# A change to a kernel

A Trainium2 kernel in raw Bass. Each change is traced through the code before it is run; then its result is given, and at the end why.

## The inputs

From the reference program:

~~~python
D_MODEL = 1024
BATCH = 1
SEQ = 512
DEPTH = 1
DEC_BATCH = 8
DEC_SEQ = 1
PAST_LEN = 2048
PAGE_SIZE = 128
HEAD_DIM = D_MODEL // 16
NSA_HEADS = 8
NSA_KV_HEADS = 2
NSA_GROUP = NSA_HEADS // NSA_KV_HEADS
MLSTM_HEADS = 4
POOL_GROUPS = 4
NSA_W = NSA_HEADS * HEAD_DIM
KV_W = NSA_KV_HEADS * HEAD_DIM
MLSTM_W = MLSTM_HEADS * HEAD_DIM
POOL_W = POOL_GROUPS * HEAD_DIM
MIX_W = NSA_W + MLSTM_W + POOL_W
IN_SPLITS = (NSA_W, 6 * KV_W, 3 * NSA_HEADS, 3 * MLSTM_W, 2 * MLSTM_HEADS, MLSTM_W, POOL_W)
IN_W = NSA_W + 6 * KV_W + 3 * NSA_HEADS + 3 * MLSTM_W + 2 * MLSTM_HEADS + MLSTM_W + POOL_W
CMP_STRIDE = 16
CMP_LEN = 2 * CMP_STRIDE
SLC_BLOCK = 64
SLC_RATIO = SLC_BLOCK // CMP_STRIDE
N_SEL = 16
WINDOW = 512
Q_BLOCK = 128
MLSTM_CHUNK = 64
POOL_WINDOWS = (2, 4, 8, 16)
POOL_STATE = 15
D_FF = 2816
FFN_CONV = 3
RMS_EPS = 1e-6
NEG = -1e30
FORCE = 1e6
kernel_name = 'hybrid_nsa_mlstm_pool_decoder_step'
~~~

The reference program's inputs, by name, type and shape:

~~~text
x_prompt: float32 [1, 512, 1024]
x_sample: float32 [8, 1, 1024]
cache_k: float32 [1, 160, 128, 2, 2, 64]
cache_v: float32 [1, 160, 128, 2, 2, 64]
cache_win_k: float32 [1, 8, 512, 2, 64]
cache_win_v: float32 [1, 8, 512, 2, 64]
state_mlstm_C: float32 [1, 8, 4, 64, 64]
state_mlstm_n: float32 [1, 8, 4, 64]
state_mlstm_m: float32 [1, 8, 4]
state_pool: float32 [1, 8, 15, 256]
state_ffn_conv: float32 [1, 8, 2, 5632]
page_table: int32 [8, 16]
c_prompt: float32 [1, 1024]
c_sample: float32 [8, 1024]
norm1_g: float32 [1, 1024]
norm2_g: float32 [1, 1024]
ada_w: float32 [1, 1024, 6144]
ada_b: float32 [1, 6144]
w_in: float32 [1, 1024, 2592]
nsa_cmp_pos: float32 [1, 2, 32, 64]
nsa_cmp_w: float32 [1, 2, 64, 64]
nsa_cmp_b: float32 [1, 2, 64]
mlstm_gate_b: float32 [1, 8]
pool_w: float32 [1, 4, 64, 64]
pool_scale: float32 [1, 256]
w_out: float32 [1, 1024, 1024]
ffn_w_up: float32 [1, 1024, 5632]
ffn_conv_w: float32 [1, 3, 5632]
ffn_conv_b: float32 [1, 5632]
ffn_w_down: float32 [1, 2816, 1024]
final_g: float32 [1024]
~~~

## The kernel

This version passes the check below. Parts that the changes do not touch are left out, as marked.

~~~python
from contextlib import ExitStack
import numpy as np
import concourse.bass as bass
from concourse import mybir
F32 = mybir.dt.float32
F32R = mybir.dt.float32r
I32 = mybir.dt.int32
ALU = mybir.AluOpType
ACT = mybir.ActivationFunctionType
AX = mybir.AxisListType.X
P = 128
D = 1024
KD = D // P
S = 512
NB = 8
T = S + NB
ST = S // P
HD = 64
G = 4
NH = 8
PAGE = 128
NPG = 16
NPHYS = 160
HALF = NPG // 2
NCB = 127
NCP = S // 16 - 1
NSB = 33
# ... lines 28 to 30 left out
SCALE = HD ** -0.5
# ... lines 32 to 34 left out
N_IN = 21
N_FM = 17
TH = T // 2
# ... lines 38 to 42 left out
def _layout(parts):
    at, out = 0, {}
# ... lines 45 to 48 left out
PAR, NPAR = _layout([("g1", 8), ("g2", 8), ("gf", 8), ("ada_b", 48), ("conv_w", 132), ("conv_b", 44), ("pool_s", 2),
                     ("wpos", 64), ("bk", 1), ("gate_b", 1), ("igb", 1), ("fgb", 1), ("c", 72),
                     ("cw", 256), ("bv", 128), ("pw", 256), ("mn", 64), ("mm", 1)])
CON, NCON = _layout([("ident", 128), ("ones", 128), ("mean", 128), ("cq", 128), ("ct", 128), ("cadd", 124), ("cmul", 124),
                     ("rw", 2), ("rcnt", 32), ("grp", 64), ("newm", 8)])
HOT = 4 * P
# ... lines 55 to 58 left out
    for half in range(2):
# ... lines 60 to 64 left out
N_A = 16 + N_IN
# ... lines 66 to 84 left out
PLACE = places()
BEFORE = [max((o for o in range(g) if PLACE[o] == PLACE[g]), default=None) for g in range(NSLOT)]
def events(first, last):
    soft = {1: "prompt_exp", 4: "cmp_exp", 6: "imp", 7: "win_exp", 13: "slc_exp", 16: "flip", 19: "ln", 21: "gates_exp"}
    out, pend = [], []
    for n in range(first, last):
        kind, t, _ = PART1[n]
# ... lines 92 to 109 left out
def trunk_kernel(nc, xT, wst, par_d, con_d, hot_d, ltri_d, pt_d, cacheA, cacheV, winK, winV, mC, mst, plst, ffst,
                 o_y, o_fm, o_vn, o_st, o_snv, o_wk, o_wv, o_C, o_m, o_pool, o_sC, o_sn, o_sm, o_spool, o_ffp, o_ffs):
    with ExitStack() as ctx:
        def sb(name, shape, dt=F32):
            return ctx.enter_context(nc.sbuf_tensor(name, shape, dt))
        def sem(name):
            return ctx.enter_context(nc.semaphore(name))
        base = -(-nc.sbuf_base // 32) * 32
        arena = sb("arena", [P, 30210])
        def at(name, col, shape, dt=F32):
            return nc.alloc_sbuf_tensor_at(name, shape, dt, offset=base + 4 * col)
        mix = arena[:, 0:4160].rearrange("p (k n) -> p k n", k=KD)
        hR = at("hR", 4160, [P, 2, KD, T], F32R)
        fR = at("fR", 12480, [P, 2, FH, T], F32R)
        big = arena[:, 12480:27464]
        pT = big[:, 0:17 * T].rearrange("p (t n) -> p t n", t=17)
# ... lines 126 to 128 left out
        kwin = big[:, 17 * T:17 * T + NB * S].rearrange("p (b n) -> p b n", b=NB)
        vpages = big[:, 17 * T:17 * T + 2 * NPG * P].rearrange("p (s j n) -> p s j n", s=2, j=NPG)
# ... lines 131 to 138 left out
        mod = sb("mod", [P, 48, 9])
        sc = sb("sc", [P, KD, 9])
        sc2 = sb("sc2", [P, KD, 9])
        ab = sb("ab", [P, KD, 9])
        sq = sb("sq", [P, 2, T])
        rstd = sb("rstd", [P, T])
        t8 = sb("t8", [P, NB])
        qs = sb("qs", [P, NB, NH])
# ... lines 147 to 156 left out
        tmp, poolA, poolB, sst, modn = lay(0, [1024, 256, 256, 2176, 256])
# ... lines 158 to 164 left out
        KEEP = 4160
        ctmp, kN, wj, dt_, wk, hN, r36, mro, hot = lay(KEEP, [1024, 1024, 1280, 1024, 256, 1024, 512, 512, HOT])
        mrow = arena[:, KEEP + 7168:KEEP + 8192].rearrange("p (a n) -> p a n", a=2)
        kN = kN.rearrange("p (t i n) -> p t i n", t=2, i=ST)
        dt_ = dt_.rearrange("p (a n) -> p a n", a=2)
        wj = (wj, arena[:, 0:1280])
        wk = [v.rearrange("p (j n) -> p j n", j=ST) for v in (wk, arena[:, 1280:1536])]
        hN = hN.rearrange("p (i n) -> p i n", i=ST)
        lfo, zro, bro = sq[:, 0, 0:S], sq[:, 1, 0:S], rstd[:, 0:S]
        pr, prT = lay(KEEP, [2048, 2048])
        pc, md = lay(KEEP + 5120 - 32 * NCP, [32 * NCP, 1024])
# ... lines 176 to 178 left out
        pc = pc.rearrange("p (u n) -> p u n", n=NCP)
# ... lines 180 to 182 left out
        swin, ptS = lay(12480 + 17 * T + NB * S, [520, (NPG + ST + 3) * 64])
        rank, simp, sel = lay(0, [NSB * NSB, 136, 4 * 34])
        sel = sel[0:64, :].rearrange("p (a n) -> p a n", a=4)
        ltri, tie = arena[:, 3120:4144], arena[:, KEEP + 7168:KEEP + 8192]
        so8, vwin = lay(KEEP + 6144, [D, 2 * S])
        vwin = vwin.rearrange("p (s c n) -> p s c n", s=2, c=ST)
# ... lines 189 to 196 left out
        kct = sb("kct", [P, P])
# ... lines 198 to 217 left out
        ps = ctx.enter_context(nc.psum_tensor("ps", [P, 8, 512], F32))
        def con_(name, a=0, b=None, rows=P):
            at, n = CON[name]
            return con[0:rows, at + a:at + (n if b is None else b)]
        def par_(name, a=0, b=None, lo=0, hi=P):
            at, n = PAR[name]
            return par[lo:hi, at + a:at + (n if b is None else b)]
        ident = con_("ident")
        hr = [slice(0, HD), slice(HD, P)]
# ... lines 227 to 230 left out
        hi_ready, lo_ready = sem("hi_ready"), sem("lo_ready")
        slot_done = sem("slot_done")
        item_done = sem("item_done")
        tokens_done, tokens_evac = sem("tokens_done"), sem("tokens_evac")
        turn_done, turn_evac = sem("turn_done"), sem("turn_evac")
        h_hi, h_lo, hs_hi = sem("h_hi"), sem("h_lo"), sem("hs_hi")
        hot_landed, ltri_landed = sem("hot_landed"), sem("ltri_landed")
# ... lines 238 to 241 left out
        vcache_landed = [sem(f"vcache_landed{i}") for i in range(2)]
        win_landed, vwin_landed = sem("win_landed"), [sem(f"vwin_landed{i}") for i in range(2)]
        vmul_ready, vmul_used = sem("vmul_ready"), sem("vmul_used")
        rec_landed = sem("rec_landed")
# ... lines 246 to 254 stand in the diff
        comp_done, pooled_ready = sem("comp_done"), sem("pooled_ready")
        blocks_done, blocks_evac = sem("blocks_done"), sem("blocks_evac")
        cmp_scored, cmp_evac, sst_moved = sem("cmp_scored"), sem("cmp_evac"), sem("sst_moved")
        kn_T, sn_T, g_T, kn_evac, sn_evac, g_exp = (sem("kn_T"), sem("sn_T"), sem("g_T"), sem("kn_evac"),
                                                    sem("sn_evac"), sem("g_exp"))
        az_ready, ln_ready, rows_ready, r_T, rt_evac = (sem("az_ready"), sem("ln_ready"), sem("rows_ready"), sem("r_T"),
                                                        sem("rt_evac"))
# ... lines 262 to 265 left out
        num_done, num_evac, hT_done, emo_ready, mmix_ready = (sem("num_done"), sem("num_evac"), sem("hT_done"),
                                                              sem("emo_ready"), sem("mmix_ready"))
# ... lines 268 to 271 left out
        csc_done, pcx_ready, pcx_exp, pc_ready = sem("csc_done"), sem("pcx_ready"), sem("pcx_exp"), sem("pc_ready")
# ... lines 273 to 275 left out
        snew_done, wsc_done, wsc_evac, sgate_moved, sg_exp = (sem("snew_done"), sem("wsc_done"), sem("wsc_evac"),
                                                                       sem("sgate_moved"), sem("sg_exp"))
        w_moved = [sem(f"w_moved{i}") for i in range(4)]
# ... lines 279 to 290 left out
        def raw_slot(g):
            kind, i = PLACE[g]
            return raw[:, i] if kind == "raw" else (early if kind == "early" else extra)[i].rearrange("p (k n) -> p k n", k=KD)
        def landed(g):
            kind, i = PLACE[g]
# ... lines 296 to 298 left out
        def windows_moved(eng):
            for done in w_moved:
                eng.wait_ge(done, 16 * NB // 4)
# ... lines 302 to 304 left out
        UNITS = [(hh, i) for hh in range(NH) for i in range(ST)]
        OFF = [0, 512, 896, 1152]
        block = ctx.enter_context(nc.Block())
        @block.sync
        def _(sp):
# ... lines 310 to 317 left out
            def page_numbers(i):
                sp.load(page_regs, ptt[0:1, i * HALF:(i + 1) * HALF])
                return [sp.snap(reg, min_val=0, max_val=NPHYS - 1) for reg in page_regs]
# ... lines 321 to 334 left out
            half = 0
# ... lines 336 to 342 left out
            for b in range(0, NB, 4):
                sp.dma_start(kwin[:, b:b + 4, :], winK[:, b:b + 4, :]).then_inc(win_landed, 16)
            sp.wait_ge(evac_act, N_A)
# ... lines 346 to 348 left out
            sp.dma_start(zs[:, :, :, 0:15], plst).then_inc(rec_landed, 16)
# ... lines 350 to 366 stand in the diff
                    sp.dma_start(smr[r, 0:128].rearrange("p (t d) -> p t d", t=2),
                                 sn[0:8, 0:512].rearrange("p (t h d) -> p t h d", t=2, h=4)[:, :, hh, :]).then_inc(rows_moved, 16)
                    sp.dma_start(smr[r, 128:144], sn[0:8, 512 + hh * 64 + e * 16:512 + hh * 64 + e * 16 + 16])\
# ... lines 370 to 375 stand in the diff
            sp.dma_start(o_st, sT[:, :, :]).then_inc(early_out, 16)
            sp.dma_start(o_snv, sn[0:NB, 7 * P:9 * P]).then_inc(early_out, 16)
            sp.dma_start(o_pool, pT[:, T_PU:T_PU + 2, S - 15:S]).then_inc(early_out, 16)
            sp.wait_ge(mmix_ready, 1)
# ... lines 380 to 396 left out
            sp.dma_start(o_wv, winV).then_inc(state_out, 16)
# ... lines 398 to 404 left out
            sp.wait_ge(h_hi, 2 * KD)
# ... lines 406 to 427 left out
        def _(pool):
            G = nc.gpsimd
# ... lines 430 to 443 left out
            def link(ins):
                chain[0] += 1
                ins.then_inc(pool_step, 1)
                pool.wait_ge(pool_step, chain[0])
            def pool_heads():
                for t in range(2):
# ... lines 450 to 452 left out
                    lo, cur = 0, 0
# ... lines 454 to 477 left out
            half = 1
            for i, g in enumerate(SPLIT):
                if i == N_IN:
                    pool.wait_ge(con_landed, 16)
                    pool.wait_ge(rec_landed, 32)
                    pool.wait_ge(mmix_ready, 1)
                    pool_heads()
                if i == 3 or (7 <= i < N_IN):
                    value_products(half)
                    half += 1
                pool.wait_ge(hi_ready, i + 1)
                nc.gpsimd.tensor_tensor(wR[:, i % 2, 1, :, :], raw[:, g % RAW, :, :], wR[:, i % 2, 0, :, :].bitcast(F32),
                                        ALU.subtract).then_inc(lo_ready, 1)
# ... lines 491 to 500 stand in the diff
                a = 2 * (n % 2)
                if kind == "ada":
                    raw_wait(pe, n)
                    for k in range(KD):
                        last = mm(ps[0:9, a, 0:P], sc[:, k, :], raw_slot(n)[:, k, :], start=(k == 0), stop=(k == KD - 1))
                    last.then_inc(slot_done, 1)
                    return
                for j in range(chunks):
# ... lines 509 to 512 left out
                    if (kind, t) in (("in", 0), ("out", 0), ("up", 0)):
                        v = ("in", "out", "up").index(kind)
                        pe.wait_ge(h_hi, v * KD + j + 1)
                        pe.wait_ge(h_lo, v * KD + j + 1)
                    if kind in ("down0", "down1") and t == 0:
                        pe.wait_ge(f_lo, FH * (kind == "down1") + j + 1)
                    src = fR if kind[:4] == "down" else hR
                    for q, (wp, hp) in enumerate(PASSES):
                        for half in range(2):
                            last = mm(ps[:, a + half, 0:TH], wR[:, i % 2, wp, k, :], src[:, hp, j, half * TH:(half + 1) * TH],
# ... lines 523 to 525 left out
                    elif j == chunks - 1:
                        last.then_inc(item_done, 1)
# ... lines 528 to 534 stand in the diff
                if ev[0] == "lin":
                    n = ev[1]
                    if n >= 2:
                        pe.wait_ge(evac_act, n - 1)
                        if n - 2 in TOKEN_ITEMS:
# ... lines 540 to 545 stand in the diff
                    pe.wait_ge(evac_act, n + 1)
                    if count["turn"] >= 2:
                        pe.wait_ge(turn_evac, count["turn"] - 1)
                    nc.tensor.transpose(ps[:, 2 * (n % 2) + 1, 0:9], turned(n, count["turn"]), ident[0:9, 0:9]).then_inc(turn_done, 1)
                    count["turn"] += 1
                elif ev[0] == "tokens":
# ... lines 552 to 556 left out
                    nc.tensor.transpose(ps[0:NB, 2 * (n % 2) + 1, 0:P], v[:, S:T], ident).then_inc(tokens_done, 1)
                elif ev[0] == "slc":
                    _, b, s = ev
                    pe.wait_ge(cache_landed[s], 16 * HALF * (b + 1))
# ... lines 561 to 564 left out
                    for j in range(2):
                        last = mm(ps[0:NH, 6 + j, :].rearrange("p (j n) -> p j n", j=4), qs[:, b, :],
                                  pages[:, s, 4 * j:4 * j + 4, P:2 * P], start=True, stop=True)
                    last.then_inc(slc_scored, 1)
                elif ev == ("soft", "imp"):
# ... lines 570 to 576 stand in the diff
                                            ident[0:64, 0:64])
                    for c in range(ST):
                        nc.tensor.transpose(ps[:, 6, c * 64:(c + 1) * 64], swin[0:64, c * P:(c + 1) * P], ident[0:64, 0:64])
                    nc.tensor.transpose(ps[0:NCB, 7, 0:64], scm[:, 0:NCB], ident[0:64, 0:64])
                    nc.tensor.transpose(ps[0:NB, 7, 64:128], sall[:, NPG * P:NPG * P + NB], ident[0:64, 0:64])
                    nc.tensor.transpose(ps[0:NB, 7, 128:192], swin[0:64, S:S + NB], ident[0:64, 0:64]).then_inc(spT_done, 1)
                elif ev[0] == "blocks":
                    b = ev[1]
                    pe.wait_ge(pooled_ready, b + 1)
                    if b:
                        pe.wait_ge(blocks_evac, b)
                        pe.wait_ge(cmp_evac, b)
# ... lines 589 to 592 left out
                elif ev[0] == "cmp":
                    b = ev[1]
                    pe.wait_ge(blocks_evac, b + 1)
                    mm(ps[0:NH, 4, 0:NCB], qs[:, b, :], kct[:, 0:NCB], start=True, stop=True).then_inc(cmp_scored, 1)
            for ev in EVENTS_A:
                step(ev)
            pe.wait_ge(evac_act, N_A)
# ... lines 600 to 602 left out
            pe.wait_ge(cmp_evac, NB)
# ... lines 604 to 608 left out
            for c, t in enumerate([T_MQ, T_MQ + 1, T_MK, T_MK + 1, T_G]):
                last = nc.tensor.transpose(ps[0:NB, c // 4, (c % 4) * P:(c % 4 + 1) * P], sT[:, t, :], ident)
            last.then_inc(sn_T, 1)
            for i in range(ST):
                last = nc.tensor.transpose(ps[:, 3, i * P:(i + 1) * P], pT[:, T_G, i * P:(i + 1) * P], ident)
            last.then_inc(g_T, 1)
            pe.wait_ge(pooled_ready, NB + 1)
# ... lines 616 to 626 stand in the diff
                last = nc.tensor.transpose(ps[:, 0, i * 36:(i + 1) * 36], r36[0:36, i * P:(i + 1) * P], ident[0:36, 0:36])
            last.then_inc(r_T, 1)
            pe.wait_ge(kn_evac, 1)
# ... lines 630 to 636 stand in the diff
                if hh:
                    pe.wait_ge(bc_evac, hh)
                mm(ps[:, 7, :], hot[0:4, hh * P:(hh + 1) * P], mro[0:4, :], start=True, stop=True).then_inc(bc_done, 1)
            def head_sums(hh, part):
# ... lines 641 to 644 left out
                for i in ((0, 1), (2,), (3,), ())[part]:
                    for j in range(i + 1):
                        at = OFF[j] + (i - j) * P
                        mm(ps[:, 6, i * 65:i * 65 + 65], wj[hh % 2][:, at:at + P], vm[:, j, hh, :], start=(j == 0), stop=(j == i))
                if part == 3:
                    for j in range(ST):
# ... lines 651 to 657 stand in the diff
                    rows, t = hr[hh % 2], hh // 2
                    if q >= 2:
                        pe.wait_ge(w_done, q - 1)
                    mm(ps[:, 4 + q % 2, 0:S - j * P], pT[rows, T_MK + t, j * P:(j + 1) * P], pT[rows, T_MQ + t, j * P:S],
# ... lines 662 to 680 stand in the diff
            pe.wait_ge(turn_evac, 48)
            pe.wait_ge(spT_evac, 1)
            pe.wait_ge(pool_ready, 1)
            for t in range(2):
                mm(ps[:, 4 + t, :], par_("pw", t * P, (t + 1) * P), md[:, t, :], start=True, stop=True)
                last = mm(ps[:, 6, t * NB:(t + 1) * NB], par_("pw", t * P, (t + 1) * P), mds[:, t, :], start=True, stop=True)
# ... lines 687 to 691 left out
            def scores(u):
                hh, i = UNITS[u]
                rows, n = hr[hh // G], (i + 1) * P
# ... lines 695 to 700 left out
            def flip(u):
# ... lines 702 to 712 left out
                nc.tensor.transpose(ps[0:NCP, 6, 0:P], pc[:, u, 0:NCP], ident).then_inc(t_done, 1)
            def values(u):
                hh, i = UNITS[u]
                rows = hr[hh // G]
# ... lines 717 to 727 left out
                mm(out, vcp[0:NCP, rows], pcT[0:NCP, u % 2, :], start=False, stop=True).then_inc(pv_done, 1)
            def sample_values(b):
                pe.wait_ge(vcache_landed[b % 2], 16 * NPG * (b // 2 + 1))
                pe.wait_ge(vwin_landed[b % 2], 16 * (b // 2 + 1))
# ... lines 732 to 748 left out
            for b in range(NB):
                last = nc.tensor.transpose(ps[:, 6, b * 8:(b + 1) * 8], so8[0:NH, b * P:(b + 1) * P], ident[0:NH, 0:NH])
            last.then_inc(soT_done, 1)
            pe.wait_ge(mix_ready, 1)
            for m, (kind, t, _) in enumerate(PART2):
# ... lines 754 to 768 stand in the diff
            chain = [0]
            def link(ins):
                chain[0] += 1
                ins.then_inc(act_step, 1)
                act.wait_ge(act_step, chain[0])
# ... lines 774 to 782 stand in the diff
                if i >= 2:
                    act.wait_ge(slot_done, SPLIT[i - 2] + 1)
                A(wR[:, i % 2, 0, :, :], raw[:, g % RAW, :, :], ACT.Identity).then_inc(hi_ready, 1)
            def normed(n, shift):
                act.wait_ge(h_sample, n + 1)
# ... lines 788 to 797 stand in the diff
                act.wait_ge(x_landed, 16 * KD)
                squares(0, k)
            act.wait_ge(var_ready, 1)
            A(rstd[:, :], rstd[:, :], ACT.Sqrt).then_inc(root_ready, 1)
            count = {"slc": 0, "ada": 0, "turn": 0}
            def step(ev):
                if ev[0] == "turn":
                    act.wait_ge(turn_done, count["turn"] + 1)
                    t = PART1[ev[1]][1]
                    A(mod[:, t, :], ps[:, 2 * (ev[1] % 2) + 1, 0:9], ACT.Identity, bias=par_("ada_b", t, t + 1)).then_inc(turn_evac, 1)
# ... lines 808 to 813 left out
                if ev[0] == "lin":
                    n = ev[1]
                    kind, t, _ = PART1[n]
# ... lines 817 to 819 left out
                    if kind == "ada":
# ... lines 821 to 824 left out
                        A(turned(n, count["ada"]), ps[0:9, 2 * (n % 2), 0:P], ACT.Identity).then_inc(evac_act, 1)
                        count["ada"] += 1
                        return
                    scale = SCALE if T_MK <= t < T_MK + 2 else 1.0
                    two = ps[:, 2 * (n % 2):2 * (n % 2) + 2, 0:TH]
                    if t < N_FM:
                        A(sT[:, t, :], two[:, 1, TH - NB:TH], ACT.Identity, scale=scale)
                        A(pT[:, t, :].rearrange("p (a n) -> p a n", a=2), two, ACT.Identity, scale=scale).then_inc(evac_act, 1)
# ... lines 833 to 836 left out
                    if t == 3:
                        act.wait_ge(evac_act, n + 1)
                        act.wait_ge(memset_done, 2)
                        for hh in range(NH):
                            rows = hr[hh // G]
# ... lines 842 to 858 left out
                elif ev[0] == "slc":
# ... lines 860 to 864 left out
                    for j in range(2):
                        at = (2 * s + j) * 512
# ... lines 867 to 872 left out
                elif ev[0] == "cmp":
# ... lines 874 to 878 left out
                    act.dma_start(sall[8 * b:8 * b + 8, 0:2048], sst[0:NH, 0:2048]).then_inc(sst_moved, 16)
                    act.dma_start(scm[8 * b:8 * b + 8, 0:NCB], sst[0:NH, 2048:2048 + NCB]).then_inc(sst_moved, 16)
                elif ev == ("soft", "prompt_exp"):
                    act.wait_ge(pcx_ready, 1)
                    A(pc[:, :, 0:NCP], pc[:, :, 0:NCP], ACT.Exp, scale=SCALE).then_inc(pcx_exp, 1)
                elif ev == ("soft", "cmp_exp"):
                    act.wait_ge(sgate_moved, 16 * NB)
                    A(sg[:, 0:3], sg[:, 0:3], ACT.Exp, scale=-1.0).then_inc(sg_exp, 1)
                    act.wait_ge(sx_in, 1)
                    A(scm[:, 0:NCB], scm[:, 0:NCB], ACT.Exp, bias=ssx[:, 1:2], scale=SCALE, accum_out=ssx[:, 2:3]).then_inc(sx_out, 1)
                elif ev == ("soft", "win_exp"):
                    act.wait_ge(sx_in, 2)
                    A(swin[0:64, 0:T], swin[0:64, 0:T], ACT.Exp, bias=ssx[:, 4:5], scale=SCALE, accum_out=ssx[:, 5:6]).then_inc(sx_out, 1)
                elif ev == ("soft", "slc_exp"):
                    act.wait_ge(sx_in, 3)
                    A(sall[:, :], sall[:, :], ACT.Exp, bias=ssx[:, 7:8], scale=SCALE, accum_out=ssx[:, 8:9]).then_inc(sx_out, 1)
                elif ev == ("soft", "ln"):
                    act.wait_ge(saz_ready, 1)
                    link(A(mv[:, 4:5], mv[:, 4:5], ACT.Exp, scale=-1.0))
                    A(mv[:, 4:5], mv[:, 4:5], ACT.Ln, bias=1.0).then_inc(sln_ready, 1)
# ... lines 899 to 910 left out
            A(sn[0:NB, 0:512], ps[0:NB, 0, :], ACT.Identity)
            last = A(sn[0:NB, 6 * P:7 * P], ps[0:NB, 1, 0:P], ACT.Identity)
            last.then_inc(sn_evac, 1)
# ... lines 914 to 932 stand in the diff
            A(enm[:, :, :], r4[:, :, 32:36], ACT.Exp, scale=-1.0).then_inc(rt_evac, 1)
            act.wait_ge(rt_evac, 1)
            for q in range(16):
# ... lines 936 to 938 left out
                for head in ([0] if q == 0 else [hh + 1] if j == 2 and hh < 3 else []):
                    act.wait_ge(bc_done, head + 1)
                    A(mrow[:, head % 2, :], ps[:, 7, :], ACT.Identity).then_inc(bc_evac, 1)
                if q == 0:
                    act.wait_ge(dmask_done, 1)
                last = A(dt_[:, q % 2, 0:P], dt_[:, q % 2, 0:P], ACT.Exp, bias=rT[:, j, hh:hh + 1])
# ... lines 945 to 950 stand in the diff
            act.wait_ge(mmix_ready, 1)
            for g in range(N_A + RAW, N_A + RAW + EXTRA):
# ... lines 953 to 958 left out
            for u in range(NU + 1):
                if u < NU:
# ... lines 961 to 964 left out
                    for r in range(2):
                        last = A(pr[:, u % 2, r, 0:(i + 1) * P], ps[:, 2 * (u % 2) + r, 0:(i + 1) * P], ACT.Exp,
                                 bias=nmx[:, u % 2, r:r + 1], scale=SCALE, accum_out=sm[:, u % 2, r:r + 1])
                    last.then_inc(p_exp, 1)
                if u >= 1:
# ... lines 970 to 974 left out
                    A(prT[:, v % 2, 0, 0:n], ps[:, 4, 0:n], ACT.Identity).then_inc(pt_act, 1)
            N2 = len(PART1)
            for k in range(KD):
                if k == 0:
                    act.wait_ge(mix_ready, 1)
                A(hR[:, 0, k, :], mix[:, k, :], ACT.Identity).then_inc(h_hi, 1)
            nhi = N_IN + 2
            for m, (kind, t, _) in enumerate(PART2):
# ... lines 983 to 991 left out
                if kind == "out":
                    act.wait_ge(x_ready, t + 1)
                    squares(1, t)
                    if t == KD - 1:
                        act.wait_ge(var_ready, 2)
                        A(rstd[:, :], rstd[:, :], ACT.Sqrt).then_inc(root_ready, 1)
                        normed(1, 24)
                elif kind == "up":
# ... lines 1000 to 1007 left out
                    A(yab[:, b, :], zb[:, b, 2:T + 2], ACT.Identity, bias=par_("conv_b", t, t + 1),
                      scale=par_("conv_w", 3 * t + 2, 3 * t + 3)).then_inc(y_ready, 1)
# ... lines 1010 to 1014 left out
                    else:
# ... lines 1016 to 1018 left out
                        A(fR[:, 0, j % FH, :], yab[:, 1, :], ACT.Identity).then_inc(f_hi, 1)
# ... lines 1020 to 1023 left out
            A(rstd[:, :], rstd[:, :], ACT.Sqrt).then_inc(root_ready, 1)
        @block.vector
        def _(dve):
            V = nc.vector
            chain = [0]
            def link(ins):
                chain[0] += 1
# ... lines 1031 to 1040 stand in the diff
                link(V.tensor_tensor(sc2[:, :, 0:NB], x[:, :, S:T], rstd[:, S:T].unsqueeze(1).broadcast_to([P, KD, NB]), ALU.mult))
                link(V.tensor_tensor(sc2[:, :, 0:NB], sc2[:, :, 0:NB], ab[:, :, 1:9], ALU.mult))
# ... lines 1043 to 1055 stand in the diff
                b, s = h // 2, h % 2
                dve.wait_ge(cache_landed[s], 16 * HALF * (b + 1))
                for w, dst in enumerate((poolA, poolB)):
                    ww = par_("wpos", 16 * w, 16 * w + 16).unsqueeze(1).unsqueeze(1).broadcast_to([P, HALF, 8, 16])
                    link(V.tensor_tensor(tmp.rearrange("p (a n j) -> p a n j", a=HALF, j=16),
# ... lines 1061 to 1077 left out
            V.tensor_tensor(sc[:, :, :], sc2[:, :, :], par_("c").rearrange("p (k n) -> p k n", k=KD), ALU.mult).then_inc(silu_ready, 1)
# ... lines 1079 to 1088 left out
                V.tensor_tensor(pooled[:, :, 0:NCB], poolA[:, :, 0:NCB], poolB[:, :, 1:NCB + 1], ALU.add).then_inc(pooled_ready, 1)
                dve.wait_ge(pooled_ready, b + 1)
# ... lines 1091 to 1096 stand in the diff
            link(V.memset(r36[0:36, :], 0.0))
            link(V.memset(zro[0:4, :], 0.0))
            link(V.tensor_scalar(r36[0:4, :], pT[0:4, T_G, 0:S], par_("gate_b", hi=4), None, ALU.add))
            link(V.tensor_scalar(bro[0:4, :], pT[32:36, T_G, 0:S], par_("gate_b", lo=32, hi=36), None, ALU.add))
# ... lines 1101 to 1109 left out
            dve.wait_ge(rt_evac, 1)
# ... lines 1111 to 1127 left out
            for q in range(17):
                if q < 16:
# ... lines 1130 to 1138 left out
                    V.tensor_scalar(wk[hh % 2][:, j, :], kN[:, hh // 2, j, (hh % 2) * HD:(hh % 2 + 1) * HD],
                                    dt_[:, q % 2, n - 1:n], None, ALU.mult).then_inc(w_done, 1)
# ... lines 1141 to 1145 left out
            dve.wait_ge(emo_ready, 1)
            link(V.tensor_scalar(dt_[:, :, :], dt_[:, :, :], 1.0, None, ALU.add))
# ... lines 1148 to 1163 stand in the diff
            dve.wait_ge(pcx_exp, 1)
            for half in range(2):
                p4 = pc[:, 16 * half:16 * half + 16, :].rearrange("p (a i) n -> p a i n", a=4)[:, :, :, 0:NCP]
                mmul = con_("cmul").rearrange("p (i n) -> p i n", i=ST).unsqueeze(1).broadcast_to([P, 4, ST, NCP])
                link(V.tensor_tensor(p4, p4, mmul, ALU.mult))
# ... lines 1169 to 1234 left out
            link(V.tensor_tensor(mv[:, 2:3], mv[:, 1:2], par_("mm"), ALU.add))
# ... lines 1236 to 1273 left out
            for u in range(NU + 2):
# ... lines 1275 to 1300 left out
                if u >= 2:
                    hh, i = UNITS[u - 2]
                    rows = hr[hh // G]
# ... lines 1304 to 1308 left out
                    V.tensor_copy(mix[rows, hh % G, i * P:(i + 1) * P], ps[rows, 7, 0:P]).then_inc(o_evac, 1)
            dve.wait_ge(soT_done, 1)
            for hh in range(NH):
                rows = hr[hh // G]
                last = V.tensor_copy(mix[rows, hh % G, S:T], ps[rows, 6, 0:64].rearrange("p (b r) -> p b r", b=NB)[:, :, hh])
            last.then_inc(mix_ready, 1)
            for k in range(KD):
                dve.wait_ge(h_hi, KD + k + 1)
                V.tensor_tensor(hR[:, 1, k, :], mix[:, k, :], hR[:, 0, k, :].bitcast(F32), ALU.subtract).then_inc(h_lo, 1)
            def residual(m, gate, done):
                kind, t, _ = PART2[m]
# ... lines 1320 to 1332 left out
                    link(last)
# ... lines 1334 to 1340 stand in the diff
                        dve.wait_ge(ffst_landed, 16)
# ... lines 1342 to 1344 left out
                elif kind == "up":
# ... lines 1346 to 1360 left out
                    else:
# ... lines 1362 to 1364 left out
                        V.tensor_tensor(fR[:, 1, j % FH, :], y, fR[:, 0, j % FH, :].bitcast(F32), ALU.subtract).then_inc(f_lo, 1)
                        dve.wait_ge(f_lo, j + 1)
# ... lines 1367 to 1372 stand in the diff
                    .then_inc(out_ready, 1)
def _constants():
    c = np.zeros((P, NCON), np.float32)
    def put(name, a, rows=P):
        at, n = CON[name]
# ... lines 1378 to 1397 left out
def _stream(w):
# ... lines 1399 to 1405 left out
    rows = np.concatenate([w_out[:512].reshape(2, G, HD, D).transpose(1, 0, 2, 3).reshape(512, D), w_out[512:]])
# ... lines 1407 to 1410 left out
def _params(w):
    p = np.zeros((P, NPAR), np.float32)
    def put(name, a, rows=slice(0, P)):
        at, n = PAR[name]
# ... lines 1415 to 1445 left out
    put("mm", np.tile(np.asarray(w["state_mlstm_m"])[0].T.reshape(32, 1), (4, 1)))
    return p
def kernel(**w):
# ... lines 1449 to 1455 left out
    ins = {
# ... lines 1457 to 1461 left out
        "ltri": np.tile(np.tril(np.ones((NSB - 1, NSB - 1), np.float32)).reshape(1, -1), (64, 1)),
# ... lines 1463 to 1509 left out
~~~

## The check

Each version is built for the chip and then run in the instruction-level simulator with its race detector on. The run must end, and the outputs must be finite and agree with the reference within bounds. A version can fail by a data race, a semaphore race, a deadlock, NaN or inf, wrong values, a read of memory that it has not written, or a refusal by the build. The simulator fills memory that was never written with NaN and refuses most reads of bytes that still belong to an earlier tile. The race detector takes semaphore waits and drains, with what follows from them, as order. Queue order serves between TensorE's matmuls and transposes, except in the row-tile case below; on another engine it does not order a compute instruction's write after an earlier compute instruction's read, whatever the distance. It also counts as data races, when nothing orders them, two engines on one PSUM bank and 32-partition quadrant, reads included; two matmuls from different row tiles of one tiling mode into one bank and quadrant; and two Pool instructions in which different Q7 cores both read or both write the same 16 partitions, the cores being counted from each operand's start partition. A wait on an engine's compute instruction covers its earlier compute instructions. Most reads of SBUF or PSUM bytes last written under another tensor's name are refused, padding included.

## Change 1, to the kernel above

~~~diff
--- before.py
+++ after.py
@@ -246,9 +246,10 @@
         ffst_landed = sem("ffst_landed")
         memset_done = sem("memset_done")
         early_out, state_out, end_out = sem("early_out"), sem("state_out"), sem("end_out")
+        sum_ready, total_done = sem("sum_ready"), sem("total_done")
         sq_ready, sq_used, var_ready, root_ready = sem("sq_ready"), sem("sq_used"), sem("var_ready"), sem("root_ready")
         silu_exp, silu_ready = sem("silu_exp"), sem("silu_ready")
-        xn_ready, h_prompt, h_sample = sem("xn_ready"), sem("h_prompt"), sem("h_sample")
+        xn_ready, h_sample = sem("xn_ready"), sem("h_sample")
         evac_act, evac_dve = sem("evac_act"), sem("evac_dve")
         qs_ready = sem("qs_ready")
         slc_scored, slc_evac = sem("slc_scored"), sem("slc_evac")
@@ -350,17 +351,6 @@
             for b in range(NB):
                 sp.dma_start(sg[b * 8:b * 8 + 8, 0:3], sn[b:b + 1, 768 + 64:768 + 88].rearrange("p (h r) -> p h r", h=8))\
                   .then_inc(sgate_moved, 16)
-            windows_moved(sp)
-            sp.dma_start(ltri[0:64, :], ltri_d).then_inc(ltri_landed, 16)
-            def load_values(b):
-                for half in range(2):
-                    for j, pg in enumerate(page_numbers(2 * b + half)):
-                        sp.dma_start(vpages[:, b % 2, half * HALF + j, :],
-                                     cacheV[bass.ds(pg, 1), :, :].rearrange("a p n -> (a p) n")).then_inc(vcache_landed[b % 2], 16)
-            def load_window(b):
-                sp.dma_start(vwin[:, b % 2], winV[:, b]).then_inc(vwin_landed[b % 2], 16)
-            sp.wait_ge(wsc_done, NB)
-            load_values(0)
             for e in range(4):
                 for hh in range(4):
                     r = slice(e * 32 + hh * 8, e * 32 + hh * 8 + 8)
@@ -370,6 +360,17 @@
                       .then_inc(rows_moved, 16)
                     sp.dma_start(smr[r, 144:146], sn[0:8, 768 + hh:768 + hh + 33:32], allow_slow_non_contiguous=True)\
                       .then_inc(rows_moved, 16)
+            def load_values(b):
+                for half in range(2):
+                    for j, pg in enumerate(page_numbers(2 * b + half)):
+                        sp.dma_start(vpages[:, b % 2, half * HALF + j, :],
+                                     cacheV[bass.ds(pg, 1), :, :].rearrange("a p n -> (a p) n")).then_inc(vcache_landed[b % 2], 16)
+            def load_window(b):
+                sp.dma_start(vwin[:, b % 2], winV[:, b]).then_inc(vwin_landed[b % 2], 16)
+            windows_moved(sp)
+            sp.dma_start(ltri[0:64, :], ltri_d).then_inc(ltri_landed, 16)
+            sp.wait_ge(wsc_done, NB)
+            load_values(0)
             load_values(1)
             sp.dma_start(o_fm, pT[:, T_KC:T_MK, 0:S]).then_inc(early_out, 16)
             sp.dma_start(o_vn, vn[:, :, :]).then_inc(early_out, 16)
@@ -491,10 +492,14 @@
         @block.tensor
         def _(pe):
             mm = nc.tensor.matmul
-            def norm_sum(n, k):
-                pe.wait_ge(sq_ready, n * KD + k + 1)
+            def norm_sum(k):
+                pe.wait_ge(sq_ready, k + 1)
                 mm(ps[:, 4, 0:TH], con_("mean"), sq[:, k % 2, 0:TH], start=(k == 0), stop=(k == KD - 1))
                 mm(ps[:, 5, 0:TH], con_("mean"), sq[:, k % 2, TH:T], start=(k == 0), stop=(k == KD - 1)).then_inc(sq_used, 1)
+            def norm_total(n):
+                pe.wait_ge(sum_ready, n * (KD - 1))
+                mm(ps[:, 4, 0:TH], con_("mean"), rstd[:, 0:TH], start=True, stop=True)
+                mm(ps[:, 5, 0:TH], con_("mean"), rstd[:, TH:T], start=True, stop=True).then_inc(total_done, 1)
             PASSES = [(0, 0), (0, 1), (1, 0)]
             def product(n):
                 kind, t, chunks = ITEMS[n]
@@ -528,7 +533,7 @@
             pe.wait_ge(con_landed, 16)
             pe.wait_ge(par_landed, 16)
             for k in range(KD):
-                norm_sum(0, k)
+                norm_sum(k)
             pe.wait_ge(silu_ready, 1)
             count = {"slc": 0, "turn": 0}
             def step(ev):
@@ -540,6 +545,8 @@
                             pe.wait_ge(tokens_evac, TOKEN_ITEMS.index(n - 2) + 1)
                         if PART1[n - 2][0] == "ada" and PART1[n][0] == "in":
                             pe.wait_ge(turn_evac, sum(i[0] == "ada" for i in PART1[:n - 1]))
+                    if n == N_A + 1:
+                        pe.wait_ge(pcx_ready, 1)
                     product(n)
                 elif ev[0] == "turn":
                     n = ev[1]
@@ -570,7 +577,7 @@
                     pe.wait_ge(imp_in, 1)
                     mm(ps[0:64, 7, 0:NCB], con_("grp", rows=64), scm[:, 0:NCB], start=True, stop=True).then_inc(imp_done, 1)
                 elif ev == ("soft", "flip"):
-                    pe.wait_ge(pcx_ready, 1)
+                    pe.wait_ge(mmix_ready, 1)
                     pe.wait_ge(sp_ready, 1)
                     for c in range(NPG):
                         nc.tensor.transpose(ps[:, 4 + c // 8, (c % 8) * 64:(c % 8 + 1) * 64], sall[:, c * P:(c + 1) * P],
@@ -616,11 +623,6 @@
             mm(ps[:, 6, 0:NCP], par_("cw", 0, P), pooled[:, 0, 0:NCP], start=True, stop=True)
             mm(ps[0:NCP, 6, P:2 * P], pooled[:, 1, 0:NCP], par_("cw", P, 2 * P), start=True, stop=False)
             mm(ps[0:NCP, 6, P:2 * P], con_("ones", 0, NCP, 1), par_("bv", hi=1), start=False, stop=True).then_inc(blocks_done, 1)
-            pe.wait_ge(win_landed, 32)
-            for b in range(NB):
-                if b >= 2:
-                    pe.wait_ge(wsc_evac, b - 1)
-                mm(ps[0:NH, (7, 2)[b % 2], :], qs[:, b, :], kwin[:, b, :], start=True, stop=True).then_inc(wsc_done, 1)
             pe.wait_ge(rows_ready, 1)
             pe.wait_ge(sn_evac, 1)
             for i in range(ST):
@@ -630,7 +632,6 @@
             pe.wait_ge(g_exp, 1)
             pe.wait_ge(blocks_evac, NB + 1)
             pe.wait_ge(hot_landed, 16)
-            pe.wait_ge(wsc_evac, NB)
             mm(ps[0:64, 6, 384:384 + NB], qs[:, :, :], sT[:, T_KS, :], start=True, stop=True)
             mm(ps[0:64, 6, 384 + NB:384 + 2 * NB], qs[:, :, :], sT[:, T_KW, :], start=True, stop=True).then_inc(snew_done, 1)
             def row_broadcast(hh):
@@ -651,7 +652,21 @@
                         last = mm(ps[0:HD, 3, hh * 65:hh * 65 + 65], wk[hh % 2][:, j, :], vm[:, j, hh, :], start=(j == 0),
                                   stop=(j == ST - 1))
                     last.then_inc(num_done, 1)
+            def window_scores(b):
+                if b == 0:
+                    pe.wait_ge(win_landed, 32)
+                else:
+                    pe.wait_ge(wsc_evac, b)
+                mm(ps[0:NH, 2, :], qs[:, b, :], kwin[:, b, :], start=True, stop=True).then_inc(wsc_done, 1)
+            def block_scores(c):
+                r, i = c // ST, c % ST
+                at = (c % 8) * 2 * NCP
+                last = mm(ps[:, r // 2, at:at + 2 * NCP], pT[:, r, i * P:(i + 1) * P], kct[:, 64:64 + 2 * NCP],
+                          start=True, stop=True)
+                if c == 4 * ST - 1:
+                    last.then_inc(csc_done, 1)
             row_broadcast(0)
+            pe.wait_ge(rt_evac, 1)
             for q in range(21):
                 if q < 16:
                     hh, j = q // 4, q % 4
@@ -662,19 +677,17 @@
                        start=True, stop=True).then_inc(mscore_done, 1)
                     if j == 1 and hh < 3:
                         row_broadcast(hh + 1)
+                    if q < NB:
+                        window_scores(q)
+                    block_scores(q)
                 if q >= 5:
                     head_sums((q - 5) // 4, (q - 5) % 4)
             pe.wait_ge(num_evac, 4)
             for t in range(2):
                 for i in range(ST):
-                    last = nc.tensor.transpose(ps[:, t, i * P:(i + 1) * P], hN[:, i, t * P:(t + 1) * P], ident)
+                    last = nc.tensor.transpose(ps[:, 4 + t, i * P:(i + 1) * P], hN[:, i, t * P:(t + 1) * P], ident)
             last.then_inc(hT_done, 1)
-            for u, (hh, i) in enumerate(UNITS):
-                rows = hr[hh // G]
-                last = mm(ps[:, 4 + u // 16, (u % 16) * 32:(u % 16) * 32 + NCP], pT[rows, hh % G, i * P:(i + 1) * P], kct[rows, 0:NCP],
-                          start=True, stop=True)
-            last.then_inc(csc_done, 1)
-            pe.wait_ge(mmix_ready, 1)
+            pe.wait_ge(wsc_evac, NB)
             for ev in EVENTS_B:
                 step(ev)
             pe.wait_ge(evac_act, len(PART1))
@@ -754,15 +767,9 @@
                 if m >= 2:
                     pe.wait_ge(evac_dve, m - 1)
                 product(len(PART1) + m)
-                if kind == "out" and t >= 2:
-                    norm_sum(1, t - 2)
                 if kind == "out" and t == KD - 1:
-                    norm_sum(1, KD - 2)
-                    norm_sum(1, KD - 1)
-                if kind == "down1" and t >= 2:
-                    norm_sum(2, t - 2)
-            norm_sum(2, KD - 2)
-            norm_sum(2, KD - 1)
+                    norm_total(1)
+            norm_total(2)
         @block.scalar
         def _(act):
             A = nc.scalar.activation
@@ -774,9 +781,11 @@
             def load_weights(g):
                 act.dma_start(raw_slot(g), wst[g, :, :].rearrange("p (k n) -> p k n", k=KD)).then_inc(landed(g), 16)
             def squares(n, k):
-                if n * KD + k >= 2:
-                    act.wait_ge(sq_used, n * KD + k - 1)
-                A(sq[:, k % 2, :], x[:, k, :], ACT.Square).then_inc(sq_ready, 1)
+                if n == 0 and k >= 2:
+                    act.wait_ge(sq_used, k - 1)
+                if n and k >= 3:
+                    act.wait_ge(sum_ready, (n - 1) * (KD - 1) + k - 2)
+                A(rstd[:, :] if n and k == 0 else sq[:, k % 2, :], x[:, k, :], ACT.Square).then_inc(sq_ready, 1)
             def hi(i):
                 g = SPLIT[i]
                 raw_wait(act, g)
@@ -788,10 +797,7 @@
                 A(hR[:, 0, :, S:T], sc2[:, :, 0:NB], ACT.Identity).then_inc(hs_hi, 1)
                 for k in range(KD):
                     act.wait_ge(xn_ready, n * KD + k + 1)
-                    A(sq[:, k % 2, 0:S], sq[:, k % 2, 0:S], ACT.Identity, bias=mod[:, shift + k, 0:1], scale=ab[:, k, 0:1])\
-                        .then_inc(h_prompt, 1)
-                    act.wait_ge(h_prompt, n * KD + k + 1)
-                    A(hR[:, 0, k, 0:S], sq[:, k % 2, 0:S], ACT.Identity).then_inc(h_hi, 1)
+                    A(hR[:, 0, k, 0:S], sq[:, k % 2, 0:S], ACT.Identity, bias=mod[:, shift + k, 0:1]).then_inc(h_hi, 1)
             act.wait_ge(par_landed, 16)
             A(sc2[:, :, :], par_("c").rearrange("p (k n) -> p k n", k=KD), ACT.Exp, scale=-1.0).then_inc(silu_exp, 1)
             for k in range(KD):
@@ -914,19 +920,12 @@
             act.wait_ge(g_T, 1)
             A(gN[:, :, :], ps[:, 3, :].rearrange("p (i n) -> p i n", i=ST)[:, :, 64:88], ACT.Exp, scale=-1.0).then_inc(g_exp, 1)
             act.wait_ge(blocks_done, NB + 1)
-            A(kct[:, 0:NCP], ps[:, 6, 0:NCP], ACT.Identity, bias=par_("bk"))
+            for g in range(2):
+                A(kct[hr[g], 64 + g * NCP:64 + (g + 1) * NCP], ps[hr[g], 6, 0:NCP], ACT.Identity, bias=par_("bk", lo=hr[g].start, hi=hr[g].stop))
             A(vcp[0:NCP, :], ps[0:NCP, 6, P:2 * P], ACT.Identity).then_inc(blocks_evac, 1)
             act.wait_ge(az_ready, 1)
             link(A(lfo[0:4, :], lfo[0:4, :], ACT.Exp, scale=-1.0))
             A(lfo[0:4, :], lfo[0:4, :], ACT.Ln, bias=1.0).then_inc(ln_ready, 1)
-            for b in range(NB):
-                act.wait_ge(wsc_done, b + 1)
-                if b >= 4:
-                    act.wait_ge(w_moved[b % 4], 16)
-                at = (b % 4) * S
-                A(sst[0:NH, at:at + S], ps[0:NH, (7, 2)[b % 2], :], ACT.Identity).then_inc(wsc_evac, 1)
-                act.wait_ge(wsc_evac, b + 1)
-                act.dma_start(swin[8 * b:8 * b + 8, 0:S], sst[0:NH, at:at + S]).then_inc(w_moved[b % 4], 16)
             act.wait_ge(r_T, 1)
             r4 = ps[:, 0, 0:ST * 36].rearrange("p (i n) -> p i n", i=ST)
             A(rT[:, :, :], r4, ACT.Identity)
@@ -945,6 +944,14 @@
                 if j < 3:
                     last = A(dt_[:, q % 2, P:S - j * P], mrow[:, hh % 2, (j + 1) * P:S], ACT.Exp, bias=rT[:, j, hh:hh + 1])
                 last.then_inc(dt_done, 1)
+                if q < NB:
+                    act.wait_ge(wsc_done, q + 1)
+                    if q >= 4:
+                        act.wait_ge(w_moved[q % 4], 16)
+                    at = (q % 4) * S
+                    A(sst[0:NH, at:at + S], ps[0:NH, 2, :], ACT.Identity).then_inc(wsc_evac, 1)
+                    act.wait_ge(wsc_evac, q + 1)
+                    act.dma_start(swin[8 * q:8 * q + 8, 0:S], sst[0:NH, at:at + S]).then_inc(w_moved[q % 4], 16)
             act.wait_ge(w_done, 16)
             A(emos[:, :, :], sT[:, T_MO:T_MO + 2, :], ACT.Exp, scale=-1.0)
             A(dt_[:, :, :], pT[:, T_MO:T_MO + 2, 0:S], ACT.Exp, scale=-1.0).then_inc(emo_ready, 1)
@@ -1031,10 +1038,17 @@
                 ins.then_inc(dve_step, 1)
                 dve.wait_ge(dve_step, chain[0])
             def root(n):
-                dve.wait_ge(sq_used, (n + 1) * KD)
+                if n == 0:
+                    dve.wait_ge(sq_used, KD)
+                else:
+                    dve.wait_ge(total_done, n)
                 V.tensor_scalar(rstd[:, :].rearrange("p (a n) -> p a n", a=2), ps[:, 4:6, 0:TH], EPS, None, ALU.add).then_inc(var_ready, 1)
                 dve.wait_ge(root_ready, n + 1)
                 link(V.reciprocal(rstd[:, :], rstd[:, :]))
+            def add_squares(n, k):
+                dve.wait_ge(sq_ready, n * KD + k + 1)
+                V.tensor_tensor(rstd[:, :], rstd[:, :], sq[:, k % 2, :], ALU.add).then_inc(sum_ready, 1)
+                dve.wait_ge(sum_ready, (n - 1) * (KD - 1) + k)
             def normed(n, gain, scale, shift):
                 link(V.scalar_tensor_tensor(ab[:, :, :], mod[:, scale:scale + KD, :], 1.0,
                                             par_(gain).unsqueeze(2).broadcast_to([P, KD, 9]), ALU.add, ALU.mult))
@@ -1043,13 +1057,15 @@
                 V.tensor_tensor(sc2[:, :, 0:NB], sc2[:, :, 0:NB], mod[:, shift:shift + KD, 1:9], ALU.add).then_inc(h_sample, 1)
                 for k in range(KD + 1):
                     if k < KD:
-                        V.tensor_tensor(sq[:, k % 2, 0:S], x[:, k, 0:S], rstd[:, 0:S], ALU.mult).then_inc(xn_ready, 1)
+                        V.scalar_tensor_tensor(sq[:, k % 2, 0:S], x[:, k, 0:S], ab[:, k, 0:1], rstd[:, 0:S], ALU.mult, ALU.mult)\
+                            .then_inc(xn_ready, 1)
                     if k == 0:
                         dve.wait_ge(hs_hi, n + 1)
                         link(V.tensor_tensor(hR[:, 1, :, S:T], sc2[:, :, 0:NB], hR[:, 0, :, S:T].bitcast(F32), ALU.subtract))
                     else:
                         dve.wait_ge(h_hi, n * 2 * KD + k)
-                        V.tensor_tensor(hR[:, 1, k - 1, 0:S], sq[:, (k - 1) % 2, 0:S], hR[:, 0, k - 1, 0:S].bitcast(F32), ALU.subtract)\
+                        V.scalar_tensor_tensor(hR[:, 1, k - 1, 0:S], sq[:, (k - 1) % 2, 0:S], mod[:, shift + k - 1, 0:1],
+                                               hR[:, 0, k - 1, 0:S].bitcast(F32), ALU.add, ALU.subtract)\
                             .then_inc(h_lo, 1)
                         dve.wait_ge(h_lo, n * 2 * KD + k)
             def half_sums(h):
@@ -1091,6 +1107,8 @@
             dve.wait_ge(evac_act, N_A)
             prompt_sums()
             dve.wait_ge(blocks_done, NB)
+            dve.wait_ge(cmp_evac, NB)
+            link(V.memset(kct[:, 64:64 + 2 * NCP], 0.0))
             V.tensor_tensor(pooled[:, :, 0:NCP], poolA[:, :, 0:NCP], poolB[:, :, 1:NCP + 1], ALU.add).then_inc(pooled_ready, 1)
             dve.wait_ge(pooled_ready, NB + 1)
             dve.wait_ge(tokens_evac, len(TOKEN_ITEMS))
@@ -1148,16 +1166,19 @@
             link(V.reciprocal(dt_[:, :, :], dt_[:, :, :]))
             dve.wait_ge(hT_done, 1)
             windows_moved(dve)
-            V.tensor_tensor(mix[:, 4:6, 0:S], ps[:, 0:2, :], dt_[:, :, :], ALU.mult).then_inc(mmix_ready, 1)
+            V.tensor_tensor(mix[:, 4:6, 0:S], ps[:, 4:6, :], dt_[:, :, :], ALU.mult).then_inc(mmix_ready, 1)
             dve.wait_ge(g_exp, 1)
             link(V.tensor_scalar(gN[:, :, :], gN[:, :, :], 1.0, None, ALU.add))
             link(V.reciprocal(gN[:, :, :], gN[:, :, :]))
             dve.wait_ge(csc_done, 1)
-            for half in range(2):
-                s4 = ps[:, 4 + half, :].rearrange("p (a i n) -> p a i n", a=4, i=ST)[:, :, :, 0:NCP]
-                p4 = pc[:, 16 * half:16 * half + 16, :].rearrange("p (a i) n -> p a i n", a=4)[:, :, :, 0:NCP]
-                madd = con_("cadd").rearrange("p (i n) -> p i n", i=ST).unsqueeze(1).broadcast_to([P, 4, ST, NCP])
-                link(V.tensor_tensor(p4, s4, madd, ALU.add))
+            madd = con_("cadd").rearrange("p (i n) -> p i n", i=ST).unsqueeze(1).broadcast_to([P, 2, ST, NCP])
+            for g in range(2):
+                for half in range(2):
+                    s4 = ps[:, half, 0:16 * NCP].rearrange("p (a i m) -> p a i m", a=2, i=ST)[:, :, :, g * NCP:(g + 1) * NCP]
+                    u = 16 * g + 8 * half
+                    p4 = pc[:, u:u + 8, :].rearrange("p (a i) n -> p a i n", a=2)
+                    last = V.tensor_tensor(p4, s4, madd, ALU.add)
+            link(last)
             link(V.tensor_reduce(mx[:, 0, :], pc[:, :, 0:NCP], AX, ALU.max))
             V.tensor_tensor(pc[:, :, 0:NCP], pc[:, :, 0:NCP], mx[:, 0, :].unsqueeze(2).broadcast_to([P, 32, NCP]), ALU.subtract)\
                 .then_inc(pcx_ready, 1)
@@ -1334,7 +1355,10 @@
             for m, (kind, t, _) in enumerate(PART2):
                 if kind == "out":
                     residual(m, 16, t + 1)
+                    if t >= 2:
+                        add_squares(1, t - 1)
                     if t == KD - 1:
+                        add_squares(1, KD - 1)
                         root(1)
                         normed(1, "g2", 32, 24)
                         V.memset(zb[:, :, 0:2], 0.0).then_inc(zero_done, 1)
@@ -1367,6 +1391,9 @@
                         dve.sem_inc(y_used, 1)
                 else:
                     residual(m, 40, KD + t + 1 if kind == "down1" else 0)
+                    if kind == "down1" and t >= 2:
+                        add_squares(2, t - 1)
+            add_squares(2, KD - 1)
             root(2)
             for k in range(KD):
                 V.scalar_tensor_tensor(x[:, k, :], x[:, k, :], par_("gf", k, k + 1), rstd[:, :], ALU.mult, ALU.mult)\
~~~

### Trace

Step 1. Inventory, in diff order.
- Semaphores: `sum_ready` and `total_done` added, `h_prompt` dropped.
- SP: the `smr` row DMAs now precede `windows_moved(sp)`, `ltri`, the wait on `wsc_done` and `load_values(0)`.
- PE norms: `norm_sum(k)` serves norm 0 only; `norm_total(n)` reads `rstd` into banks 4 and 5.
- PE step: item `N_A + 1` waits for `pcx_ready`; "flip" waits for `mmix_ready`.
- PE: the window loop is removed, with its waits on `wsc_evac`; `window_scores` (bank 2) and `block_scores` (banks 0, 1) enter the q loop after a wait on `rt_evac`.
- PE: the `hN` transposes move to banks 4 and 5; the wait on `mmix_ready` before EVENTS_B becomes one on `wsc_evac`, NB.
- ACT: `squares` gets new waits and a `rstd` target; `normed` has one pass; `kct` is written as two diagonal blocks; window evacuation joins the q loop.
- DVE: `root`, `add_squares`, `normed`, `kct` memset, the `mix` product from banks 4:6, and `pc` from banks 0 and 1.

Step 2. Norm 0. PE increments `sq_used` eight times and `root(0)` waits for 8. `squares(0, k)` from k=2 waits for k-1, so k=2 waits for 1 and reuses `sq[0]` after its matmuls. That is sound.

Step 3. Norms 1 and 2, by count. `squares(1, 0)` writes `rstd` and makes `sq_ready` 9; `squares(1, 1)` makes it 10. `add_squares(1, 1)` waits for 10, which covers both ACT writes, and then waits for `sum_ready` 1. `squares(1, 3)` rewrites `sq[1]` after `sum_ready` 0+3-2 = 1, the add that read it. k=7 waits for 5 and add 7 makes 7. DVE calls adds 1 to 6 at t=2..7, then 7. `norm_total(1)` waits for 7, the exact final value. For n=2 the values are 8..14, and `norm_total(2)` waits for 14.
Could ACT overwrite `rstd` or `sq` while DVE's `normed(1)` still reads them? `squares(2, 0)` should follow the `x_ready` of a down1 residual, which DVE issues after its waits on `h_lo`. The call itself is left out. The mean of the summed squares equals the sum of the means, so the value holds.

Step 4. Does `root` overwrite `rstd` while PE reads it? It waits for `total_done` n, carried by the later of the two matmuls; the wait covers the earlier. ACT's square root waits for `var_ready`. Both matmuls are start and stop, so no accumulation is exposed.

Step 5. `normed`. DVE writes `sq[k%2] = x*ab*rstd`; `ab` is linked before use. ACT adds `mod` into `hR[:, 0]`, and DVE forms (sq + mod) - hi. At k=2 DVE rewrites `sq[0]`; trip 1 waited for `h_hi` n*16+1 (ACT's read) and `h_lo` n*16+1 (its own). At k=7, trip 6 waited for 6. The same sum reaches both halves, so lo is the residue. The scalars are [P, 1] SBUF operands starting in quadrant 0, as do the tensors, so the VectorE quadrant warning is not met.

Step 6. `kct`. Are there unwritten bytes or a race under columns 64:126? DVE waits for `cmp_evac` NB, so the last cmp matmul's read of `kct[:, 0:NCB]` is over, and so is ACT's earlier block write, through `blocks_evac` and `cmp_scored`. The memset is linked before `pooled_ready` NB+1; PE waits for that, then raises `blocks_done` NB+1, then ACT writes the two blocks. PE's `blocks_evac` NB+1 wait precedes the scores. 64+62 = 126 fits 128. PE itself waits for `cmp_evac` NB before the same later work, so DVE's new wait closes no cycle.

Step 7. `block_scores`. c=0: r=0, i=0, bank 0, columns 0:62. c=7: r=1, i=3, bank 0, columns 434:496. c=15: r=3, bank 1, columns 434:496. Rows 0:64 meet columns 0:31 and rows 64:128 meet 31:62; the rest is zero. Column block g therefore holds head 4g+r. DVE takes bank `half`, a=2, i=4, m=62, into u = 16g+8half+4a+i, which equals hh*4+i. `madd` has 4*31 = 124 values. The layout agrees.
Bank 0 held `r4`, which ACT reads before `rt_evac`; PE waits for it. Bank 1 held `sn`, covered by `sn_evac`.

Step 8. `window_scores` in the loop. q=0: `win_landed` 32, bank 2; ACT waits for `wsc_done` 1, copies, and sends. q=1: PE waits for `wsc_evac` 1. q=4: ACT waits for `w_moved[0]` at 16 before reusing sst column 0; the next DMA on that semaphore is issued only after that wait, so two flights never share the count. q=7 ends it; each `w_moved` ends at 32, as `windows_moved` expects.
Does a cycle form? PE trip q needs ACT trip q-1, whose `wsc_done` q was produced in PE trip q-1. ACT's head copies at j=2 need a broadcast issued at j=1. PE's w_done wait is for q-1, two trips behind. No circle appears in the printed lines; ACT lines 936 to 938 are left out.

Step 9. sst occupies arena columns 1536:3584 for the windows, while `wj[1]` and `wk[1]` end at 1536. `mix[4:6]` begins at 2080 and overlaps, but DVE calls `windows_moved` before writing it. `ltri` at 3120 also follows `windows_moved(sp)`. `vpages` overlays `kwin`, and `load_values(0)` still follows `wsc_done` NB.

Step 10. The early `smr` DMAs read `sn`, as does the gate DMA just before them. The placement of `smr` is left out, so an overlay there cannot be judged.

Step 11. Banks 4 and 5 with `hN`. The last mscore readers precede `w_done` 16, and `num_evac` 4 depends on the last head sums, whose waits are left out but whose operands are that data. DVE reads after `hT_done`; flip, the next printed writer, waits for `mmix_ready`.

Step 12. With the wait on `mmix_ready` gone, what may EVENTS_B touch early? N_A = 37: product 37 uses bank 2 (after `wsc_evac` 8), and its turn uses bank 3 (after `evac_act` 38, which ACT raises only after `mmix_ready`). Product 38 uses bank 0 and its turn bank 1, where DVE reads `csc`; `if n == N_A + 1: pe.wait_ge(pcx_ready, 1)` stands first. "imp" uses bank 7, whose last broadcast copy on ACT precedes the `dt_done` behind the head sums; flip, which also writes bank 6, waits for `sp_ready`.
Does `pcx_ready` need anything from item 38? DVE before it needs `emo_ready`, `hT_done`, the window moves, `g_exp` and `csc_done`, all earlier on PE. ACT's wait on `mmix_ready` is met by DVE alone.

Step 13. `pc` starts at KEEP+4128, over `dt_`, `wk` and `hN`. DVE has waited for `hT_done`, and the linked `gN` operations cover its own `dt_` read in the `mix` product. The four `pc` writes are disjoint and `link(last)` covers them before the reduce.

Step 14. Weighing. No printed line gives a fault. The riskiest new access is the `csc` data left in banks 0 and 1 while ada items resume there; the wait on `pcx_ready` at item 38 closes it. The residual doubt lies in unseen placements such as `smr`, and in hidden waits. The forecast is a pass.

Verdict before the run: it passes the check (chance of passing: 82 in 100).

### Result

The version passed the check.

## Why change 1 passed

A near version failed with a data race:

~~~text
PsumBankConflict: PSUM bank conflict (core 0): PE WRITE(ps) and the earlier Activation READ(ps) both use PSUM bank 2, partitions 0-31, and nothing orders them: the earlier instruction is Activation instruction #180 and engine PE is only synchronized with Activation instructions through #174.
Prior Instruction I-9669 : ACT Activation out=[dt.float32@vn_set:[[1024, 128], [256, 4], [1, 128]]] in=[dt.float32@ps_set+1024:[[4096, 128], [1, 512]], 0, 1, 0] func=ActivationFunctionType.Identity  update:S[tokens_evac]++1
[cut]
~~~

From that version to this one:

~~~diff
--- before.py
+++ after.py
@@ -542,10 +542,10 @@
                     if n >= 2:
                         pe.wait_ge(evac_act, n - 1)
-                    if n == N_A + 1:
-                        pe.wait_ge(pcx_ready, 1)
                         if n - 2 in TOKEN_ITEMS:
                             pe.wait_ge(tokens_evac, TOKEN_ITEMS.index(n - 2) + 1)
                         if PART1[n - 2][0] == "ada" and PART1[n][0] == "in":
                             pe.wait_ge(turn_evac, sum(i[0] == "ada" for i in PART1[:n - 1]))
+                    if n == N_A + 1:
+                        pe.wait_ge(pcx_ready, 1)
                     product(n)
                 elif ev[0] == "turn":
~~~

The easiest place to break is the guard around `product(n)`, where this change inserts `if n == N_A + 1: pe.wait_ge(pcx_ready, 1)`. In the passing version it stands after the two bank-reuse waits, so `pe.wait_ge(tokens_evac, TOKEN_ITEMS.index(n - 2) + 1)` still runs whenever item n - 2 is a token item.

The near version put the new `if` above those waits, at the indentation of `if n >= 2:`, one level left of theirs. They became its body and ran only for n = 38. Other products kept only `pe.wait_ge(evac_act, n - 1)`. That count covers the main evacuation of item n - 2, but not the later ACT copy that increments `tokens_evac`.

The message shows such a copy, reading `ps_set+1024`. At 512 fp32 a bank that is bank 2, the base bank of odd items. It writes `vn` and is Activation #180, while PE is synchronized only through #174. The PE write is likely the product two items later; the message does not name it.

The deciding rule comes from the message and the Trainium skill's PSUM page: two engines on one bank and quadrant need an order, reads included. The pass reports none missing, so it also supports `pcx_ready` guarding banks 0 and 1. A version without that wait was not run.

The trace in hindsight. The forecast was right. Step 12 decided it: from item 38 on, banks 0 and 1 are reused only after `pcx_ready`. It did not look at where that `if` sits relative to the `tokens_evac` and `turn_evac` waits, which is what the near version broke.

Step 12 also says DVE's needs before `pcx_ready` are "all earlier on PE". Of those five, only `hT_done` and `csc_done` are PE increments. ACT raises `emo_ready` and `g_exp`, and the window moves are DMAs issued by ACT. The absence of a cycle still holds.

Steps 3, 8, 10 and 11 leaned on left-out lines. The pass settles in the simulator the doubts over the `smr` placement, the `squares` calls and a hidden cycle; it says nothing of the chip.

To carry over. When a one-off wait is added among the waits that guard reuse of a PSUM bank, check by indentation that each older wait still runs for every item. Check too that an evacuation count covers every reader of the bank, including a second copy made after the counted one.
